# One decoder layer: gated short convolution, windowed pooling, RMS norms, projections

A Trainium2 kernel in Tile, and a series of changes to it. Each change is traced through the code, then its result is given.

The kernel keeps 1056 tokens (1024 prompt, 32 sample) in transposed layout in three column groups of 352. Each fp32 operand of the projections, the pool product and the output product is split into a high and a low F32R part, so that one product is three TensorE passes into a PSUM bank. The row factor R = 1/rms is formed from column sums of squares and applied when VectorE evacuates the projections. A manual schedule covers the first three projections and the first column group of the fourth; after it each projection feeds the convolution or pooling branch, and the split results in `mix` feed the output product. Rows 0 to 639 leave through `out_tail` in row layout and columns 640 to 1055 through `chan_tail` in channel layout, while Tile's slots and dependency tracking order engines and DMAs.

## The reference

~~~python
import jax, jax.numpy as jnp
from jax import lax
import numpy as np
D_MODEL = 1024
BATCH = 1
SEQ = 1024
DEPTH = 1
DEC_BATCH = 8
DEC_SEQ = 4
PAST_LEN = 8192
PAGE_SIZE = 128
D_MIX = D_MODEL
D_CONV = D_MIX // 2
CONV_HEADS = 8
D_POOL = D_MIX - D_CONV
POOL_WINDOWS = (2, 4, 8, 16)
N_POOL_GROUPS = len(POOL_WINDOWS)
POOL_GC = D_POOL // N_POOL_GROUPS
POOL_MAX = max(POOL_WINDOWS)
CONV_W = 3
D_IN = 4 * D_CONV + 2 * D_POOL
EPS = 1e-6
kernel_name = "hymba_conv_pool_decoder_step"
def _rmsnorm(x, g):
    xf = x.astype(jnp.float32)
    r = lax.rsqrt(jnp.mean(xf * xf, axis=-1, keepdims=True) + EPS)
    return (xf * r).astype(x.dtype) * g
def _mixer(h, conv_buf, pool_buf, n_past, w_in, conv_w, pool_w, pool_scale, w_out):
    bsz, s, _ = h.shape
    proj = jnp.einsum('bsd,de->bse', h, w_in)
    b_g, c_g, u, z_a, v, z_b = jnp.split(
        proj, [D_CONV, 2 * D_CONV, 3 * D_CONV, 4 * D_CONV, 4 * D_CONV + D_POOL], axis=-1)
    cu = c_g * u
    up = jnp.concatenate([conv_buf.astype(cu.dtype), cu], axis=1)
    yc = conv_w[0] * up[:, 0:s]
    for k in range(1, CONV_W):
        yc = yc + conv_w[k] * up[:, k:k + s]
    y_a = b_g * yc * jax.nn.silu(z_a)
    new_conv = up[:, -(CONV_W - 1):]
    vp = jnp.concatenate([pool_buf.astype(v.dtype), v], axis=1)
    vpf = vp.astype(jnp.float32)
    cs = jnp.concatenate([jnp.zeros((bsz, 1, D_POOL), jnp.float32),
                          jnp.cumsum(vpf, axis=1)], axis=1)
    cs_end = cs[:, POOL_MAX:POOL_MAX + s]
    pos = n_past + jnp.arange(s, dtype=jnp.int32) + 1
    means = []
    for gi, w in enumerate(POOL_WINDOWS):
        sl = slice(gi * POOL_GC, (gi + 1) * POOL_GC)
        wsum = cs_end[..., sl] - cs[:, POOL_MAX - w:POOL_MAX - w + s, sl]
        cnt = jnp.minimum(pos, w).astype(jnp.float32)[None, :, None]
        means.append(wsum / cnt)
    mean = jnp.concatenate(means, axis=-1)
    pooled = (mean - v.astype(jnp.float32)).astype(v.dtype)
    pooled = pooled.reshape(bsz, s, N_POOL_GROUPS, POOL_GC)
    pooled = jnp.einsum('bsgc,gcd->bsgd', pooled, pool_w).reshape(bsz, s, D_POOL)
    y_b = pooled * pool_scale * jax.nn.silu(z_b)
    new_pool = vp[:, -(POOL_MAX - 1):]
    y = jnp.einsum('bse,ed->bsd', jnp.concatenate([y_a, y_b], axis=-1), w_out)
    return y, new_conv, new_pool
def setup_inputs(seed: int = 0) -> dict:
    key = jax.random.key(seed)
    ks = jax.random.split(key, 12)
    f32 = jnp.float32
    x_prompt = jax.random.normal(ks[0], (BATCH, SEQ, D_MODEL), f32)
    x_sample = jax.random.normal(ks[1], (DEC_BATCH, DEC_SEQ, D_MODEL), f32)
    state_conv = jax.random.normal(ks[2], (DEPTH, DEC_BATCH, CONV_W - 1, D_CONV), f32)
    state_pool = jax.random.normal(ks[3], (DEPTH, DEC_BATCH, POOL_MAX - 1, D_POOL), f32)
    norm_g = 1.0 + 0.02 * jax.random.normal(ks[4], (DEPTH, D_MODEL), f32)
    w_in = jax.random.normal(ks[5], (DEPTH, D_MODEL, D_IN), f32) * D_MODEL ** -0.5
    conv_w = jax.random.normal(ks[6], (DEPTH, CONV_W, D_CONV), f32) * CONV_W ** -0.5
    pool_w = jax.random.normal(ks[7], (DEPTH, N_POOL_GROUPS, POOL_GC, POOL_GC), f32) * POOL_GC ** -0.5
    pool_scale = 1.0 + 0.02 * jax.random.normal(ks[8], (DEPTH, D_POOL), f32)
    w_out = jax.random.normal(ks[9], (DEPTH, D_MIX, D_MODEL), f32) * D_MIX ** -0.5
    final_g = 1.0 + 0.02 * jax.random.normal(ks[10], (D_MODEL,), f32)
    return {"x_prompt": x_prompt, "x_sample": x_sample,
            "state_conv": state_conv, "state_pool": state_pool,
            "norm_g": norm_g, "w_in": w_in, "conv_w": conv_w, "pool_w": pool_w,
            "pool_scale": pool_scale, "w_out": w_out, "final_g": final_g}
def reference(x_prompt, x_sample, state_conv, state_pool, norm_g, w_in, conv_w, pool_w,
              pool_scale, w_out, final_g):
    hp, hs = x_prompt, x_sample
    zero_conv = jnp.zeros((BATCH, CONV_W - 1, D_CONV), x_prompt.dtype)
    zero_pool = jnp.zeros((BATCH, POOL_MAX - 1, D_POOL), x_prompt.dtype)
    conv_p, pool_p, conv_s, pool_s = [], [], [], []
    for l in range(DEPTH):
        yp, ncp, npp = _mixer(_rmsnorm(hp, norm_g[l]), zero_conv, zero_pool, 0,
                              w_in[l], conv_w[l], pool_w[l], pool_scale[l], w_out[l])
        ys, ncs, nps = _mixer(_rmsnorm(hs, norm_g[l]), state_conv[l], state_pool[l], PAST_LEN,
                              w_in[l], conv_w[l], pool_w[l], pool_scale[l], w_out[l])
        hp = hp + yp
        hs = hs + ys
        conv_p.append(ncp); pool_p.append(npp); conv_s.append(ncs); pool_s.append(nps)
    y_prompt = _rmsnorm(hp, final_g)
    y_sample = _rmsnorm(hs, final_g)
    new_state_conv_p = jnp.stack(conv_p, axis=0)
    new_state_pool_p = jnp.stack(pool_p, axis=0)
    new_state_conv_s = jnp.stack(conv_s, axis=0)
    new_state_pool_s = jnp.stack(pool_s, axis=0)
    return (y_prompt, y_sample, new_state_conv_p, new_state_pool_p, new_state_conv_s, new_state_pool_s)
_drawn_inputs = setup_inputs
def setup_inputs(seed=0):
    import zlib
    import numpy as np
    out = dict(_drawn_inputs(seed))
    spreads = {}
    factors = {}
    for name, (base, spread) in spreads.items():
        noise = np.random.default_rng([zlib.crc32(name.encode()), seed]).standard_normal(out[name].shape)
        drawn = base * np.exp(spread * noise) if base else spread * noise
        out[name] = __import__('jax').numpy.asarray(drawn.astype(out[name].dtype))
    for name, factor in factors.items():
        out[name] = (out[name] * factor).astype(out[name].dtype)
    return out
~~~

## The kernel

This version passes the check below.

~~~python
from contextlib import ExitStack
import concourse.bass as bass
import concourse.tile as tile
from concourse import mybir
from concourse._compat import with_exitstack
F32 = mybir.dt.float32
F32R = mybir.dt.float32r
AF = mybir.ActivationFunctionType
ALU = mybir.AluOpType
P = 128
D = 1024
KD = D // P
SEQ = 1024
NB, NS = 8, 4
NSAMP = NB * NS
TOK = SEQ + NSAMP
NT = 3
TN = TOK // NT
NG = 4
NJ = 4
TAPS = 3
PM = 16
NWARM = 9
EPS = 1e-6
NF = 3
M_ORDER = [("v", 0), ("zb", 0), ("zb", 1), ("v", 1), ("v", 2), ("zb", 2), ("v", 3), ("zb", 3)]
M_ORDER += [(q, j) for j in range(NJ) for q in ("c", "u", "za", "b")]
M_BASE = {"b": 0, "c": 512, "u": 1024, "za": 1536, "v": 2048, "zb": 2560}
E_ORDER = [4, 5, 6, 7, 0, 1, 2, 3]
WF = NF * P + 1
NTT = 5
T0 = NTT * P
TC = TOK - T0
C_CW = 0
C_PS = C_CW + TAPS * NJ
C_CNT = C_PS + NG
C_FG = C_CNT + PM
C_ALL = C_FG + KD
@with_exitstack
def trunk(ctx, tc, xt, xres, xct, w_first, w_in, w_out, pool_w, par, fg, sconv, spool,
          yt, yc_out, nconv_p, npool_p, nconv_s, npool_s):
    nc = tc.nc
    cst = ctx.enter_context(tc.tile_pool(name="cst", bufs=1))
    big = ctx.enter_context(tc.tile_pool(name="big", bufs=8))
    wp = ctx.enter_context(tc.tile_pool(name="wp", bufs=3))
    tp = ctx.enter_context(tc.tile_pool(name="tp", bufs=6))
    sm = ctx.enter_context(tc.tile_pool(name="sm", bufs=4))
    ps = ctx.enter_context(tc.tile_pool(name="ps", bufs=8, space=bass.MemoryType.PSUM))
    cols = [slice(n * TN, (n + 1) * TN) for n in range(NT)]
    def tmp(name):
        return tp.tile([P, TOK], F32, tag="tmp", name=name)
    def bank(name):
        return ps.tile([P, 512], F32, tag="ps", name=name)
    xraw = [big.tile([P, 6, TN], F32, tag="mix", name=f"xraw_{i}") for i in range(4)]
    def x_of(n, k, m=1):
        q = n * KD + k
        return xraw[q // 6][:, q % 6:q % 6 + m, :]
    def load_x(n, k, m):
        nc.sync.dma_start(x_of(n, k, m), xt[:, n * KD + k:n * KD + k + m, :])
    wfraw = {}
    def load_wf(k, m):
        if k % 2 == 0:
            pool, tag = (wp, "wraw") if k < 6 else (tp, "tmp")
            t = pool.tile([P, 2, WF], F32, tag=tag, name=f"wfraw_{k}")
            wfraw[k], wfraw[k + 1] = t[:, 0, :], t[:, 1, :]
            wfraw[k, 2] = t
        dst = wfraw[k, 2] if m == 2 else wfraw[k].rearrange("p (o c) -> p o c", o=1)
        nc.sync.dma_start(dst, w_first[:, k:k + m, :])
    for k, m in ((0, 1), (1, 1), (2, 1), (3, 1), (4, 2), (6, 2)):
        load_wf(k, m)
        load_x(0, k, m)
    load_x(1, 0, 4)
    load_x(1, 4, 4)
    wraw = {}
    def load_w(i):
        t = wp.tile([P, KD, P], F32, tag="wraw", name=f"wraw_{i}")
        nc.sync.dma_start(t, w_in[:, i - NF])
        wraw[i] = t
    load_x(2, 0, 2)
    load_x(2, 2, 6)
    load_w(NF)
    eps = cst.tile([P, 1], F32, name="eps")
    nc.vector.memset(eps, EPS)
    warm = cst.tile([P, 1], F32, name="warm")
    nc.scalar.activation(warm[:, 0:1], eps, AF.Sqrt)
    ones = cst.tile([P, P], F32, name="ones")
    nc.vector.memset(ones, 1.0)
    onesr = cst.tile([P, P], F32R, name="onesr")
    nc.vector.tensor_copy(onesr, ones)
    part = cst.tile([P, C_ALL], F32, name="part")
    nc.sync.dma_start(part, par)
    pwraw = wp.tile([P, NG, P], F32, tag="wraw", name="pwraw")
    nc.sync.dma_start(pwraw, pool_w)
    scb = cst.tile([P, NJ, 6 * NB], F32, name="scb")
    nc.sync.dma_start(scb[:, :, 0:2 * NB], sconv)
    spb = cst.tile([P, NG, 19 * NB], F32, name="spb")
    nc.sync.dma_start(spb[:, :, 0:15 * NB], spool)
    fgt = cst.tile([P, D], F32, name="fgt")
    nc.sync.dma_start(fgt, fg.partition_broadcast(P))
    vb = cst.tile([P, PM + TOK], F32, name="vb")
    nc.vector.memset(vb[:, 0:PM], 0.0)
    up = vb[:, PM - 2:]
    ncp = cst.tile([P, NJ, 2], F32, name="ncp")
    npp = cst.tile([P, NG, PM - 1], F32, name="npp")
    R = cst.tile([P, TOK], F32, name="R")
    R2 = cst.tile([P, TOK], F32, name="R2")
    def split(dst, src):
        nc.scalar.activation(dst[:, 0], src, AF.Copy)
        nc.vector.tensor_tensor(dst[:, 1], src, dst[:, 0].bitcast(F32), op=ALU.subtract)
    wfirst = [big.tile([P, 2, 2, NF * P], F32R, tag="mix", name=f"wf_{i}") for i in range(KD // 2)]
    wt = {}
    def w_of(i, a, k):
        if i < NF:
            return wfirst[k // 2][:, a, k % 2, i * P:(i + 1) * P]
        return wt[i][:, a, k, :]
    def split_w(i):
        t = wp.tile([P, 2, KD, P], F32R, tag="wt", name=f"wt_{i}")
        split(t, wraw.pop(i))
        wt[i] = t
    xs = [big.tile([P, 2, TOK], F32R, tag="x", name=f"x_{k}") for k in range(KD)]
    gain = cst.tile([P, KD], F32, name="gain")
    def prep_x(n, k):
        c = cols[n]
        src = x_of(n, k)[:, 0, :]
        gk = wfraw[k][:, NF * P:] if n == 0 else gain[:, k:k + 1]
        nc.scalar.activation(xs[k][:, 0, c], src, AF.Copy, scale=gk)
        nc.vector.scalar_tensor_tensor(
            xs[k][:, 1, c], src, gk, xs[k][:, 0, c].bitcast(F32), op0=ALU.mult, op1=ALU.subtract)
    def prep_first(k):
        w = wfirst[k // 2][:, :, k % 2, :]
        split(w, wfraw[k][:, :NF * P])
        prep_x(0, k)
        nc.vector.tensor_copy(gain[:, k:k + 1], wfraw[k][:, NF * P:])
    acc = tmp("acc")
    def norm_x(n):
        for k in range(0, KD, 2):
            norm_pair(n, k)
    def norm_pair(n, k):
        c = cols[n]
        if True:
            sq = tp.tile([P, 2, TN], F32, tag="tmp", name=f"sq_{n}_{k}")
            nc.scalar.activation(sq, x_of(n, k, 2), AF.Square)
            if k == 0:
                nc.gpsimd.tensor_tensor(acc[:, c], sq[:, 0], sq[:, 1], op=ALU.add)
            else:
                nc.gpsimd.tensor_tensor(sq[:, 0], sq[:, 0], sq[:, 1], op=ALU.add)
                nc.gpsimd.tensor_tensor(acc[:, c], acc[:, c], sq[:, 0], op=ALU.add)
    def sums_row(sums, name, whole=False):
        w = sums.shape[1]
        pt = bank(f"pr_{name}")[:, :w]
        if whole:
            nc.tensor.matmul(pt, ones, sums, start=True, stop=True)
        else:
            two = tp.tile([P, 2, TC], F32R, tag="tmp", name=f"two_{name}")[:, :, :w]
            split(two, sums)
            for a in (1, 0):
                nc.tensor.matmul(pt, onesr, two[:, a], start=a == 1, stop=a == 0)
        return pt
    def rows_rsqrt(out, pt, name):
        t = tp.tile([P, 512], F32, tag="tmp", name=f"rt_{name}")[:, :pt.shape[1]]
        nc.scalar.activation(t, pt, AF.Sqrt, scale=1.0 / D, bias=eps[:, 0:1])
        nc.vector.reciprocal(out, t)
        yield
        nc.vector.scalar_tensor_tensor(t, pt, D * EPS, out, op0=ALU.add, op1=ALU.mult)
        yield
        nc.vector.tensor_tensor(t, t, out, op=ALU.mult)
        yield
        nc.vector.tensor_scalar(t, t, -0.5 / D, 1.5, op0=ALU.mult, op1=ALU.add)
        yield
        nc.vector.tensor_tensor(out, out, t, op=ALU.mult)
    pm = {}
    def product(i, n, k, a, b, start, stop):
        nc.tensor.matmul(pm[i, n], w_of(i, a, k), xs[k][:, b, cols[n]], start=start, stop=stop)
    def project(i, n):
        pm[i, n] = bank(f"pm_{i}_{n}")[:, :TN]
        seq = [(k, a, b) for k in range(KD) for a, b in ((0, 1), (1, 0))]
        seq += [(k, 0, 0) for k in range(KD)]
        for s, (k, a, b) in enumerate(seq):
            product(i, n, k, a, b, s == 0, s == len(seq) - 1)
    def project_first(n, k):
        if k == 0:
            for i in range(NF):
                pm[i, n] = bank(f"pm_{i}_{n}")[:, :TN]
        for s, (a, b) in enumerate(((0, 0), (1, 0), (0, 1))):
            for i in range(NF):
                product(i, n, k, a, b, k == 0 and s == 0, k == KD - 1 and s == 2)
    def evac1(i, n, out, in1):
        nc.vector.tensor_tensor(out[:, cols[n]], pm[i, n], in1[:, cols[n]], op=ALU.mult)
    def evac(i, out, in1):
        for n in range(NT):
            evac1(i, n, out, in1)
    mix = []
    def finish_mix(m, name):
        t = big.tile([P, 2, TOK], F32R, tag="mix", name=name)
        split(t, m)
        mix.append(t)
    def silu(z):
        nc.scalar.activation(z, z, AF.Silu)
        return z
    pooled = {}
    szb = {}
    def after_v(g):
        w = 2 << g
        nc.scalar.copy(spb[:, g, 15 * NB:], vb[:, PM + SEQ:])
        nc.scalar.copy(npp[:, g, :], vb[:, PM + SEQ - 15:PM + SEQ])
        a, sa = vb, spb[:, g, :]
        bufs = [tp.tile([P, PM + SEQ], F32, tag="tmp", name=f"win_{g}_{z}") for z in range(min(g + 1, 2))]
        sbufs = [sm.tile([P, 19 * NB], F32, tag="swin", name=f"swin_{g}_{z}") for z in range(min(g + 1, 2))]
        st = 0
        for l in range(g + 1):
            s = 1 << l
            lo2 = 2 * s
            o, so = bufs[l % 2], sbufs[l % 2]
            nc.vector.tensor_tensor(o[:, lo2:], a[:, lo2:PM + SEQ], a[:, lo2 - s:PM + SEQ - s], op=ALU.add)
            st += s
            nc.vector.tensor_tensor(so[:, st * NB:], sa[:, st * NB:], sa[:, (st - s) * NB:(19 - s) * NB], op=ALU.add)
            a, sa = o, so
        pl = tmp(f"pl_{g}")
        nc.vector.scalar_tensor_tensor(pl[:, 0:SEQ], a[:, PM:], 1.0 / w, vb[:, PM:PM + SEQ],
                                       op0=ALU.mult, op1=ALU.subtract)
        nc.vector.scalar_tensor_tensor(pl[:, SEQ:], sa[:, 15 * NB:], 1.0 / w, spb[:, g, 15 * NB:],
                                       op0=ALU.mult, op1=ALU.subtract)
        e = w - 1
        ft = sm.tile([P, PM], F32, tag="first", name=f"first_{g}")
        nc.vector.tensor_tensor(ft[:, :e], a[:, PM:PM + e], part[:, C_CNT:C_CNT + e], op=ALU.mult)
        nc.vector.tensor_tensor(pl[:, 0:e], ft[:, :e], vb[:, PM:PM + e], op=ALU.subtract)
        t = big.tile([P, 2, TOK], F32R, tag="mix", name=f"pooled_{g}")
        split(t, pl)
        pooled[g] = t
    def pool_linear(g):
        m = tmp(f"yb_{g}")
        for n in range(NT):
            pt = bank(f"pp_{g}_{n}")
            for s, (a, b) in enumerate(((0, 1), (1, 0), (0, 0))):
                nc.tensor.matmul(pt[:, :TN], pws[:, a, g, :], pooled[g][:, b, cols[n]],
                                 start=(s == 0), stop=(s == 2))
            nc.vector.scalar_tensor_tensor(m[:, cols[n]], pt[:, :TN], part[:, C_PS + g:C_PS + g + 1],
                                           szb[g][:, cols[n]], op0=ALU.mult, op1=ALU.mult)
        finish_mix(m, f"mixb_{g}")
    keep = {}
    def after_a(q, j, i):
        if q == "c":
            keep["t"] = tmp(f"t_{j}")
            evac(i, keep["t"], R2)
        elif q == "u":
            evac(i, up[:, 2:], keep["t"])
            nc.scalar.copy(scb[:, j, 2 * NB:], up[:, 2 + SEQ:])
            nc.scalar.copy(ncp[:, j, :], up[:, SEQ:SEQ + 2])
            yc = tmp(f"yc_{j}")
            cw = [part[:, C_CW + 4 * t + j:C_CW + 4 * t + j + 1] for t in range(TAPS)]
            nc.scalar.activation(yc[:, :SEQ], up[:, 0:SEQ], AF.Copy, scale=cw[0])
            nc.scalar.activation(yc[:, SEQ:], scb[:, j, 0:NSAMP], AF.Copy, scale=cw[0])
            for t in (1, 2):
                nc.vector.scalar_tensor_tensor(yc[:, :SEQ], up[:, t:t + SEQ], cw[t], yc[:, :SEQ],
                                               op0=ALU.mult, op1=ALU.add)
                nc.vector.scalar_tensor_tensor(yc[:, SEQ:], scb[:, j, t * NB:t * NB + NSAMP], cw[t],
                                               yc[:, SEQ:], op0=ALU.mult, op1=ALU.add)
            nc.vector.tensor_tensor(yc, yc, R, op=ALU.mult)
            keep["yc"] = yc
        elif q == "za":
            z = tmp(f"sza_{j}")
            evac(i, z, R)
            silu(z)
            nc.vector.tensor_tensor(z, z, keep["yc"], op=ALU.mult)
            keep["z"] = z
        else:
            m = tmp(f"ya_{j}")
            evac(i, m, keep["z"])
            finish_mix(m, f"mixa_{j}")
    def after(i):
        q, j = M_ORDER[i]
        if q == "v":
            evac(i, vb[:, PM:], R)
            after_v(j)
        elif q == "zb":
            szb[j] = tmp(f"szb_{j}")
            evac(i, szb[j], R)
            silu(szb[j])
        else:
            after_a(q, j, i)
    szb[0], szb[1] = tmp("szb_0"), tmp("szb_1")
    heads = [vb[:, PM:], szb[0], szb[1]]
    pws = cst.tile([P, 2, NG, P], F32R, name="pws")
    ET = mybir.EngineType
    wz = tp.tile([P, 512], mybir.dt.bfloat16, tag="tmp", name="wz")
    nc.vector.memset(wz, 0.0)
    pw = bank("warm")
    for _ in range(NWARM):
        nc.tensor.matmul(pw, wz[:, 0:P], wz, start=True, stop=True)
    def scale_rows(n, fill=()):
        fill = iter(fill)
        for _ in rows_rsqrt(R[:, cols[n]], pr[n], f"{n}"):
            f = next(fill, None)
            if f:
                f()
        for f in fill:
            f()
        for i in range(NF):
            evac1(i, n, heads[i], R)
    pr = {}
    with tc.manual_schedule(engines={ET.PE, ET.Activation, ET.DVE, ET.Pool}):
        for k in range(KD):
            prep_first(k)
            project_first(0, k)
        for k in range(KD):
            prep_x(1, k)
            if k % 2:
                norm_pair(0, k - 1)
        for k in range(KD):
            project_first(1, k)
            if k == 4:
                pr[0] = sums_row(acc[:, cols[0]], "0", whole=True)
        for k in range(6):
            prep_x(2, k)
            if k % 2:
                norm_pair(1, k - 1)
        def last_x(k):
            prep_x(2, k)
            if k % 2:
                norm_pair(1, k - 1)
        scale_rows(0, [lambda k=k: last_x(k) for k in (6, 7)])
        split_w(NF)
        project(0, 2)
        project(1, 2)
        norm_x(2)
        pr[1] = sums_row(acc[:, cols[1]], "1")
        scale_rows(1)
        project(2, 2)
        split(pws, pwraw)
        project(NF, 0)
        pr[2] = sums_row(acc[:, cols[2]], "2")
        scale_rows(2)
        nc.scalar.activation(R2, R, AF.Square)
    load_w(NF + 1)
    project(NF, 1)
    project(NF, 2)
    split_w(NF + 1)
    after_v(0)
    silu(szb[0])
    silu(szb[1])
    after(NF)
    NM = len(M_ORDER)
    wo = {}
    def load_wo(k):
        t = wp.tile([P, KD, P], F32, tag="wraw", name=f"woraw_{k}")
        nc.sync.dma_start(t, w_out[:, k].rearrange("p (a b) -> p a b", b=P))
        return t
    def split_wo(k, pool, tag):
        t = pool.tile([P, 2, D], F32R, tag=tag, name=f"wo_{k}")
        split(t, load_wo(k).rearrange("p a b -> p (a b)"))
        wo[k] = t
    linear_after = {NF + 1: 0, NF + 2: 1, NF + 4: 2, NF + 6: 3}
    for i in range(NF + 1, NM):
        if i + 1 < NM:
            load_w(i + 1)
        for n in range(NT):
            project(i, n)
        if i + 1 < NM:
            split_w(i + 1)
        else:
            split_wo(0, wp, "wt")
            split_wo(1, wp, "wt")
        after(i)
        if i in linear_after:
            pool_linear(linear_after[i])
    nc.sync.dma_start(npool_p, npp)
    nc.sync.dma_start(npool_s, spb[:, :, 4 * NB:])
    nc.sync.dma_start(nconv_p, ncp)
    nc.sync.dma_start(nconv_s, scb[:, :, 4 * NB:])
    for k in range(2, KD):
        split_wo(k, big, "x")
    PASSES = ((1, 0), (0, 1), (0, 0))
    zt = {}
    for t in range(NTT):
        zt[t] = tp.tile([P, D], F32, tag="tmp", name=f"zt_{t}")
        nc.sync.dma_start(zt[t], xres[t * P:(t + 1) * P])
    def pieces(t):
        cut = (0, 512, 768, 1024) if t == NTT - 1 else (0, 512, 1024)
        return [(slice(a, b), bank(f"po_{t}_{a}")[:, :b - a]) for a, b in zip(cut, cut[1:])]
    def out_mm(c, pt, t, k):
        for s, (a, b) in enumerate(PASSES):
            nc.tensor.matmul(pt, mix[k][:, b, t * P:(t + 1) * P], wo[k][:, a, c],
                             start=(k == 0 and s == 0), stop=(k == KD - 1 and s == 2))
    def out_tail(t, pcs):
        z = zt[t]
        last = t == NTT - 1
        ss = sm.tile([P, 3], F32, tag="ss", name=f"ss_{t}")
        for i, (c, pt) in enumerate(pcs):
            nc.vector.tensor_tensor(z[:, c], pt, z[:, c], op=ALU.add)
            nc.scalar.activation(pt, z[:, c], AF.Square, accum_out=ss[:, i:i + 1])
        rest = sm.tile([P, 2], F32, tag="rest", name=f"rest_{t}")
        if len(pcs) == 3:
            nc.vector.tensor_tensor(rest[:, 1:2], ss[:, 0:1], ss[:, 1:2], op=ALU.add)
        head = rest[:, 1:2] if len(pcs) == 3 else ss[:, 0:1]
        nc.vector.tensor_scalar(rest[:, 0:1], head, 1.0 / D, EPS, op0=ALU.mult, op1=ALU.add)
        nc.vector.tensor_scalar(rest[:, 1:2], rest[:, 0:1], -0.5, None, op0=ALU.mult)
        if last:
            for j, (c, _) in enumerate(pcs):
                eng = nc.gpsimd if j == len(pcs) - 1 else nc.vector
                eng.tensor_tensor(z[:, c], z[:, c], fgt[:, c], op=ALU.mult)
        i = len(pcs) - 1
        s1 = sm.tile([P, 1], F32, tag="s1", name=f"s1_{t}")
        nc.scalar.activation(s1, ss[:, i:i + 1], AF.Sqrt, scale=1.0 / D, bias=rest[:, 0:1])
        h = sm.tile([P, 1], F32, tag="h", name=f"h_{t}")
        nc.vector.scalar_tensor_tensor(h, ss[:, i:i + 1], -0.5 / D, rest[:, 1:2], op0=ALU.mult, op1=ALU.add)
        r = sm.tile([P, 1], F32, tag="r", name=f"r_{t}")
        u = sm.tile([P, 1], F32, tag="u", name=f"u_{t}")
        nc.vector.reciprocal(r, s1)
        nc.vector.tensor_scalar(u, r, r[:, 0:1], h[:, 0:1], op0=ALU.mult, op1=ALU.mult)
        nc.vector.scalar_tensor_tensor(r, u, 1.5, r, op0=ALU.add, op1=ALU.mult)
        rows = slice(t * P, (t + 1) * P)
        if last:
            H = 640
            nc.vector.tensor_scalar(z[:, :H], z[:, :H], r[:, 0:1], None, op0=ALU.mult)
            nc.scalar.activation(z[:, H:], z[:, H:], AF.Copy, scale=r[:, 0:1])
            nc.sync.dma_start(yt[rows, :H], z[:, :H])
            nc.scalar.dma_start(yt[rows, H:], z[:, H:])
        else:
            nc.vector.scalar_tensor_tensor(z, z, r[:, 0:1], fgt, op0=ALU.mult, op1=ALU.mult)
            nc.sync.dma_start(yt[rows], z)
    zc = {}
    def load_zc(d, m, tag):
        t = wp.tile([P, m, TC], F32, tag=tag, name=f"zc_{d}")
        nc.sync.dma_start(t, xct[:, d:d + m, :])
        for q in range(m):
            zc[d + q] = t[:, q, :]
        zc[d, m] = t
    first = [0, 1, 2]
    pcs = {t: pieces(t) for t in first}
    for k in range(KD):
        for t in first:
            for c, pt in pcs[t]:
                out_mm(c, pt, t, k)
    load_zc(0, 4, "wt")
    load_zc(4, 2, "wraw")
    load_zc(6, 2, "wraw")
    for t in first:
        out_tail(t, pcs[t])
    accc = R2[:, :TC]
    for d in range(KD):
        pt = bank(f"pc_{d}")[:, :TC]
        for k in range(KD):
            for s, (a, b) in enumerate(PASSES):
                nc.tensor.matmul(pt, wo[k][:, a, d * P:(d + 1) * P], mix[k][:, b, T0:],
                                 start=(k == 0 and s == 0), stop=(k == KD - 1 and s == 2))
        nc.vector.tensor_tensor(zc[d], pt, zc[d], op=ALU.add)
        if d == 0:
            nc.scalar.activation(accc, zc[d], AF.Square)
        else:
            nc.scalar.activation(pt, zc[d], AF.Square)
            nc.vector.tensor_tensor(accc, pt, accc, op=ALU.add)
    def chan_tail():
        rc = R[:, :TC]
        for _ in rows_rsqrt(rc, sums_row(accc, "c"), "c"):
            pass
        for d0, m in ((0, 4), (4, 2), (6, 2)):
            for d in range(d0, d0 + m):
                nc.vector.scalar_tensor_tensor(zc[d], zc[d], part[:, C_FG + d:C_FG + d + 1], rc,
                                               op0=ALU.mult, op1=ALU.mult)
            nc.sync.dma_start(yc_out[:, d0:d0 + m, :], zc[d0, m])
    for t in range(len(first), NTT):
        p2 = pieces(t)
        for i, (c, pt) in enumerate(p2):
            for k in range(KD):
                out_mm(c, pt, t, k)
            if t == len(first) and i == 0:
                chan_tail()
        out_tail(t, p2)
_INS = [
    ("xt", (P, NT * KD, TN)), ("xres", (T0, D)), ("xct", (P, KD, TC)), ("w_first", (P, KD, WF)),
    ("w_in", (P, len(M_ORDER) - NF, KD, P)),
    ("w_out", (P, KD, D)), ("pool_w", (P, NG, P)), ("par", (P, C_ALL)), ("fg", (D,)),
    ("sconv", (P, NJ, 2 * NB)), ("spool", (P, NG, 15 * NB)),
]
_OUTS = [
    ("yt", (T0, D)), ("yc", (P, KD, TC)), ("nconv_p", (P, NJ, 2)), ("npool_p", (P, NG, PM - 1)),
    ("nconv_s", (P, NJ, 2 * NB)), ("npool_s", (P, NG, 15 * NB)),
]
def _lay_out(x_prompt, x_sample, state_conv, state_pool, norm_g, w_in, conv_w, pool_w,
             pool_scale, w_out, final_g):
    import numpy as np
    f = lambda a: np.asarray(a, dtype=np.float32)
    x = np.concatenate([f(x_prompt)[0], f(x_sample).transpose(1, 0, 2).reshape(NSAMP, D)], axis=0)
    xt = x.reshape(NT, TN, KD, P).transpose(3, 0, 2, 1).reshape(P, NT * KD, TN)
    xct = x[T0:].reshape(TC, KD, P).transpose(2, 1, 0)
    w = f(w_in)[0]
    wi = np.stack([
        w[:, M_BASE[q] + i * P:M_BASE[q] + (i + 1) * P].reshape(KD, P, P).transpose(1, 0, 2)
        for q, i in M_ORDER], axis=1)
    wf = np.concatenate([wi[:, :NF].transpose(0, 2, 1, 3).reshape(P, KD, NF * P),
                         f(norm_g)[0].reshape(KD, P).T[:, :, None]], axis=2)
    wo = f(w_out)[0].reshape(KD, P, D)[E_ORDER].transpose(1, 0, 2)
    par = np.concatenate([
        f(conv_w)[0].reshape(TAPS * NJ, P).T,
        f(pool_scale)[0].reshape(NG, P).T,
        np.broadcast_to((1.0 / np.arange(1, PM + 1)).astype(np.float32), (P, PM)),
        f(final_g).reshape(KD, P).T,
    ], axis=1)
    sc = f(state_conv)[0].reshape(NB, 2, NJ, P).transpose(3, 2, 1, 0).reshape(P, NJ, 2 * NB)
    sp = f(state_pool)[0].reshape(NB, 15, NG, P).transpose(3, 2, 1, 0).reshape(P, NG, 15 * NB)
    arrays = dict(xt=xt, xres=x[:T0], xct=xct, w_first=wf, w_in=wi[:, NF:], w_out=wo, pool_w=f(pool_w)[0].transpose(1, 0, 2), par=par,
                  fg=f(final_g), sconv=sc, spool=sp)
    return {f"in_{n}_dram": np.ascontiguousarray(arrays[n]) for n, _ in _INS}
def _give_back(r):
    import numpy as np
    yt, yc, ncp, npp, ncs, nps = (np.asarray(r[f"out_{n}_dram"]) for n, _ in _OUTS)
    c = np.ascontiguousarray
    y = np.concatenate([yt, yc.transpose(2, 1, 0).reshape(TC, D)], axis=0)
    return (
        c(y[:SEQ].reshape(1, SEQ, D)),
        c(y[SEQ:].reshape(NS, NB, D).transpose(1, 0, 2)),
        c(ncp.transpose(2, 1, 0).reshape(1, 1, 2, NJ * P)),
        c(npp.transpose(2, 1, 0).reshape(1, 1, 15, NG * P)),
        c(ncs.reshape(P, NJ, 2, NB).transpose(3, 2, 1, 0).reshape(1, NB, 2, NJ * P)),
        c(nps.reshape(P, NG, 15, NB).transpose(3, 2, 1, 0).reshape(1, NB, 15, NG * P)),
    )
def kernel(**inputs):
    import concourse.bacc as _bacc
    from concourse.bass_utils import run_bass_kernel_spmd as _run
    arrays = _lay_out(**inputs)
    nc = _bacc.Bacc("TRN2", target_bir_lowering=False, num_devices=1, dynamic_dma_scratch_size=1024)
    args = [nc.dram_tensor(f"in_{n}_dram", s, F32, kind="ExternalInput").ap() for n, s in _INS]
    args += [nc.dram_tensor(f"out_{n}_dram", s, F32, kind="ExternalOutput").ap() for n, s in _OUTS]
    with tile.TileContext(nc) as tc:
        trunk(tc, *args)
    r = _run(nc, [arrays], core_ids=[0])
    return _give_back(r.results[0])
~~~

## The check

Each version is built for the chip and then run in the instruction-level simulator with its race detector on. The run must end, and the outputs must be finite and agree with the reference within bounds. A version can fail by a data race (a PSUM bank conflict among them), a semaphore race, a deadlock, NaN or inf, wrong values, a read of memory that it has not written, or a refusal by the build. The simulator fills memory that was never written with NaN and refuses most reads of bytes that still belong to an earlier tile. Tile gives a tile its slot at its first write; tiles of one tag take their slots in the order in which the code first writes them, while other ready work may be reordered; a deadlock over slots is found when the kernel is built.

## Change 1, to the kernel above

~~~diff
--- before.py
+++ after.py
@@ -282,11 +282,6 @@
     heads = [vb[:, PM:], szb[0], szb[1]]
     pws = cst.tile([P, 2, NG, P], F32R, name="pws")
     ET = mybir.EngineType
-    wz = tp.tile([P, 512], mybir.dt.bfloat16, tag="tmp", name="wz")
-    nc.vector.memset(wz, 0.0)
-    pw = bank("warm")
-    for _ in range(NWARM):
-        nc.tensor.matmul(pw, wz[:, 0:P], wz, start=True, stop=True)
     def scale_rows(n, fill=()):
         fill = iter(fill)
         for _ in rows_rsqrt(R[:, cols[n]], pr[n], f"{n}"):
~~~

The change deletes the wz tile, its memset, the PSUM bank pw and the NWARM matmuls that run on it before the manual schedule. Two things are to be checked: whether no later instruction depends on wz, pw or what those matmuls left in PSUM, and whether the remaining tiles of tags tmp and ps still obtain their slots in code order without a wait that cannot end.

The names `wz` and `pw` stand only in the five deleted lines: the memset writes `wz`, and the loop reads it and writes `pw`. The matmuls that remain open their own sums: `project_first` passes `k == 0 and s == 0` as start for each of its three banks, `project` passes `s == 0`, and the first sums row has `start=True`. A `[P, 512]` F32 tile is one 2 KiB bank. The Trainium skill, page "PSUM — Partial Sum Buffer", states that such a first matmul clears the bank's written bits in its quadrants and overwrites, so older PSUM contents do not enter.

Tag ps now runs pm_0_0 to pm_2_0, pm_0_1 to pm_2_1, pr_0, pm_0_2: eight banks. pm_1_2 waits for `scale_rows(0)`, which reads pr_0 and evacuates the first three, all written by earlier matmuls.

Tag tmp runs wfraw_6, sq_0_0, acc, sq_0_2, sq_0_4, sq_0_6: six slots. sq_1_0 follows the last read of wfraw_6 in `prep_first(7)`. Both waits end on earlier work.

Verdict: it passes the check.

Result: the version passed the check.

## Change 2, to the kernel above

~~~diff
--- before.py
+++ after.py
@@ -51,6 +51,11 @@
         return tp.tile([P, TOK], F32, tag="tmp", name=name)
     def bank(name):
         return ps.tile([P, 512], F32, tag="ps", name=name)
+    wz = tp.tile([P, 512], mybir.dt.bfloat16, tag="tmp", name="wz")
+    nc.gpsimd.memset(wz, 0.0)
+    pw = bank("warm")
+    for _ in range(NWARM):
+        nc.tensor.matmul(pw, wz[:, 0:P], wz, start=True, stop=True)
     xraw = [big.tile([P, 6, TN], F32, tag="mix", name=f"xraw_{i}") for i in range(4)]
     def x_of(n, k, m=1):
         q = n * KD + k
~~~

The change adds a group of NWARM matmuls on a wz tile zeroed by nc.gpsimd at the top of the kernel, leaving the existing group in place. Two things are to be checked: whether the two tiles named wz and the two banks named warm stay separate tiles, and whether the additional tmp and ps tiles leave every later tile of those tags a slot that becomes free.

Each `tp.tile` call and each `bank` call returns a new tile; the tag selects the slots, and the name is a label. The first nine matmuls are issued with the first `wz` and `pw` objects before the later lines rebind those Python names. The first group therefore waits on `nc.gpsimd.memset` and the second on `nc.vector.memset`. Every one of these matmuls has `start=True, stop=True` and overwrites its own bank, so the two groups share no tile.

Tag tmp is first written in the order first wz, wfraw_6, second wz, sq_0_0, acc, sq_0_2, which is six slots. sq_0_4 takes the slot of the first wz, whose readers are nine matmuls that need only the gpsimd memset.

Tag ps is written in the order warm, warm, pm_0_0 to pm_2_0, pm_0_1 to pm_2_1, which is eight banks. pr_0 and pm_0_2 take the two warm banks, whose matmuls need only the two memsets. pm_1_2 takes a bank evacuated by `scale_rows(0)`, which reads pr_0 and the finished first group, all written by earlier matmuls.

Verdict: it passes the check.

Result: the version passed the check.

## Change 3, to the kernel above

~~~diff
--- before.py
+++ after.py
@@ -20,7 +20,7 @@
 NJ = 4
 TAPS = 3
 PM = 16
-NWARM = 9
+NWARM = 8
 EPS = 1e-6
 NF = 3
 M_ORDER = [("v", 0), ("zb", 0), ("zb", 1), ("v", 1), ("v", 2), ("zb", 2), ("v", 3), ("zb", 3)]
@@ -51,6 +51,11 @@
         return tp.tile([P, TOK], F32, tag="tmp", name=name)
     def bank(name):
         return ps.tile([P, 512], F32, tag="ps", name=name)
+    wz = tp.tile([P, 512], mybir.dt.bfloat16, tag="tmp", name="wz")
+    nc.gpsimd.memset(wz, 0.0)
+    pw = bank("warm")
+    for _ in range(NWARM):
+        nc.tensor.matmul(pw, wz[:, 0:P], wz, start=True, stop=True)
     xraw = [big.tile([P, 6, TN], F32, tag="mix", name=f"xraw_{i}") for i in range(4)]
     def x_of(n, k, m=1):
         q = n * KD + k
@@ -282,11 +287,6 @@
     heads = [vb[:, PM:], szb[0], szb[1]]
     pws = cst.tile([P, 2, NG, P], F32R, name="pws")
     ET = mybir.EngineType
-    wz = tp.tile([P, 512], mybir.dt.bfloat16, tag="tmp", name="wz")
-    nc.vector.memset(wz, 0.0)
-    pw = bank("warm")
-    for _ in range(NWARM):
-        nc.tensor.matmul(pw, wz[:, 0:P], wz, start=True, stop=True)
     def scale_rows(n, fill=()):
         fill = iter(fill)
         for _ in rows_rsqrt(R[:, cols[n]], pr[n], f"{n}"):
@@ -328,11 +328,11 @@
         project(2, 2)
         split(pws, pwraw)
         project(NF, 0)
+        project(NF, 1)
         pr[2] = sums_row(acc[:, cols[2]], "2")
         scale_rows(2)
         nc.scalar.activation(R2, R, AF.Square)
     load_w(NF + 1)
-    project(NF, 1)
     project(NF, 2)
     split_w(NF + 1)
     after_v(0)
@@ -395,9 +395,11 @@
         nc.vector.tensor_scalar(rest[:, 0:1], head, 1.0 / D, EPS, op0=ALU.mult, op1=ALU.add)
         nc.vector.tensor_scalar(rest[:, 1:2], rest[:, 0:1], -0.5, None, op0=ALU.mult)
         if last:
-            for j, (c, _) in enumerate(pcs):
-                eng = nc.gpsimd if j == len(pcs) - 1 else nc.vector
-                eng.tensor_tensor(z[:, c], z[:, c], fgt[:, c], op=ALU.mult)
+            for c, _ in pcs[:-1]:
+                nc.vector.tensor_tensor(z[:, c], z[:, c], fgt[:, c], op=ALU.mult)
+            G, H = 384, pcs[-1][0].start
+            zg = tp.tile([P, D - H], F32, tag="tmp", name="zg")
+            nc.gpsimd.tensor_tensor(zg, z[:, H:], fgt[:, H:], op=ALU.mult)
         i = len(pcs) - 1
         s1 = sm.tile([P, 1], F32, tag="s1", name=f"s1_{t}")
         nc.scalar.activation(s1, ss[:, i:i + 1], AF.Sqrt, scale=1.0 / D, bias=rest[:, 0:1])
@@ -410,11 +412,11 @@
         nc.vector.scalar_tensor_tensor(r, u, 1.5, r, op0=ALU.add, op1=ALU.mult)
         rows = slice(t * P, (t + 1) * P)
         if last:
-            H = 640
-            nc.vector.tensor_scalar(z[:, :H], z[:, :H], r[:, 0:1], None, op0=ALU.mult)
-            nc.scalar.activation(z[:, H:], z[:, H:], AF.Copy, scale=r[:, 0:1])
-            nc.sync.dma_start(yt[rows, :H], z[:, :H])
-            nc.scalar.dma_start(yt[rows, H:], z[:, H:])
+            nc.vector.tensor_scalar(z[:, :G], z[:, :G], r[:, 0:1], None, op0=ALU.mult)
+            nc.scalar.activation(z[:, G:H], z[:, G:H], AF.Copy, scale=r[:, 0:1])
+            nc.vector.tensor_scalar(z[:, H:], zg, r[:, 0:1], None, op0=ALU.mult)
+            nc.sync.dma_start(yt[rows, :G], z[:, :G])
+            nc.scalar.dma_start(yt[rows, G:], z[:, G:])
         else:
             nc.vector.scalar_tensor_tensor(z, z, r[:, 0:1], fgt, op0=ALU.mult, op1=ALU.mult)
             nc.sync.dma_start(yt[rows], z)
~~~

The change moves the warm-up to the top with eight matmuls, brings project(NF, 1) into the manual schedule, and forms the last row tile's final columns through a new tile zg. Two things are to be checked: whether the ps banks suffice for pm[NF, 1] before pr[2] and scale_rows(2), and whether zg gets a tmp slot and every yt column is scaled exactly once.

`project(NF, 1)` reads wt[3], written by `split_w(NF)`, and `cols[1]` of `xs`, written by `prep_x(1, k)`; both stand earlier. Before it, pm_0_1 to pm_2_1, pm_0_2, pm_1_2, pr_1, pm_2_2 and pm_3_0 can hold all eight banks. pm_3_1 then waits for `scale_rows(1)`, which reads pr_1 and evacuates the three `cols[1]` banks from matmuls already ahead on PE. That frees four, and with pm_3_1 and pr_2 six of eight are in use when `scale_rows(2)` reads.

At the end, tag tmp holds zt_0 to zt_4 in five slots and two_c in the sixth. rt_c and zg take slots of zt_0 to zt_2, released by `nc.sync.dma_start(yt[rows], z)` in the first three `out_tail` calls, which precede `chan_tail()`.

For the last tile H is 768 and G is 384. fgt multiplies 0:512 and 512:768 on vector and 768:1024 into zg. r multiplies 0:384, 384:768 and, from zg, 768:1024. The DMAs carry 0:384 and 384:1024. Each column is scaled once.

Verdict: it passes the check.

Result: the version passed the check.

## Change 4, on top of change 3

~~~diff
--- before.py
+++ after.py
@@ -51,11 +51,6 @@
         return tp.tile([P, TOK], F32, tag="tmp", name=name)
     def bank(name):
         return ps.tile([P, 512], F32, tag="ps", name=name)
-    wz = tp.tile([P, 512], mybir.dt.bfloat16, tag="tmp", name="wz")
-    nc.gpsimd.memset(wz, 0.0)
-    pw = bank("warm")
-    for _ in range(NWARM):
-        nc.tensor.matmul(pw, wz[:, 0:P], wz, start=True, stop=True)
     xraw = [big.tile([P, 6, TN], F32, tag="mix", name=f"xraw_{i}") for i in range(4)]
     def x_of(n, k, m=1):
         q = n * KD + k
~~~

The change removes the early wz tile, its nc.gpsimd memset, the bank pw and the NWARM matmuls, so the kernel has no warm-up matmuls. Two things are to be checked: whether every PSUM accumulation starts correctly without the earlier writes to pw, and whether the tmp and ps tiles used in the manual schedule still get slots whose release does not depend on later work.

The sums open with their own start flag: `k == 0 and s == 0` in `project_first`, `out_mm` and the pc loop, `s == 0` in `project` and `pool_linear`, and `start=a == 1` or `start=True` in `sums_row`. Each sum has a `bank` of 512 F32 to itself. On the page "PSUM — Partial Sum Buffer" the Trainium skill says the first flagged matmul clears the bits over its whole bank and overwrites, so no sum needs an earlier write.

In ps, pm_0_0 to pm_2_0, pm_0_1 to pm_2_1, pr_0 and pm_0_2 fill eight banks. pm_1_2 waits for `scale_rows(0)`, fed by pr_0. Later pm_3_1 waits for `scale_rows(1)`, fed by pr_1. Both sums stand on PE ahead of the matmul that waits.

In tmp, wfraw_6, sq_0_0, acc, sq_0_2, sq_0_4, sq_0_6 fill six slots. wfraw_6 ends in `prep_first(7)` and each sq at its gpsimd add. Once acc, szb_0 and szb_1 are held, three slots rotate among sq, two and rt tiles, each released by operations that precede the next tile.

Verdict: it passes the check.

Result: the version passed the check.

## Change 5, to the kernel above

~~~diff
--- before.py
+++ after.py
@@ -436,7 +436,7 @@
     load_zc(6, 2, "wraw")
     for t in first:
         out_tail(t, pcs[t])
-    accc = R2[:, :TC]
+    accc = cst.tile([P, TC], F32, name="accc")
     for d in range(KD):
         pt = bank(f"pc_{d}")[:, :TC]
         for k in range(KD):
@@ -451,8 +451,7 @@
             nc.vector.tensor_tensor(accc, pt, accc, op=ALU.add)
     def chan_tail():
         rc = R[:, :TC]
-        for _ in rows_rsqrt(rc, sums_row(accc, "c"), "c"):
-            pass
+        rows_rsqrt(rc, accc, "c")
         for d0, m in ((0, 4), (4, 2), (6, 2)):
             for d in range(d0, d0 + m):
                 nc.vector.scalar_tensor_tensor(zc[d], zc[d], part[:, C_FG + d:C_FG + d + 1], rc,
~~~

The change gives accc its own cst tile and replaces the loop over rows_rsqrt on sums_row(accc, "c") with a direct call on accc. Two things are to be checked: whether the call rows_rsqrt(rc, accc, "c") issues the instructions that fill rc before zc is scaled, and whether the sums passed to it cover all D channels on every partition.

`rows_rsqrt` contains `yield`, so it is a Python generator function: calling it returns a generator, and its body runs only when iterated. `scale_rows` iterates it with a `for`. The new line `rows_rsqrt(rc, accc, "c")` drops the generator, so no Sqrt, reciprocal or correction is issued and nothing in `chan_tail` writes `rc`.

`rc` is `R[:, :TC]`, with TC = 1056 - 640 = 416. It still holds the input-norm factors that `scale_rows(0)` and `scale_rows(1)` wrote for tokens 0 to 415. The `scalar_tensor_tensor` in `chan_tail` multiplies zc for tokens 640 to 1055 by them, so token 640 + q gets the input factor of token q instead of its own final factor. The bytes are written and finite, but prompt rows 640 to 1023 and all 32 sample rows are wrong.

The argument holds a second fault: `accc` sums eight squares per partition over d, and the ones-matmul of `sums_row` that added the 128 partitions is gone. It is not reached, because the body that would read `accc` never runs.

Verdict: it gives wrong values.

Result: the version gave wrong values.

~~~text
output 0 (1, 1024, 1024): relative error 9.383e-02 (under 2e-2 is asked for); farthest at (0, 1010, 881): -4.6209516525268555 for -3.5499186515808105
output 1 (8, 4, 1024): relative error 1.575e-01 (under 2e-2 is asked for); farthest at (7, 1, 534): -4.7735514640808105 for -3.889159679412842
output 2 (1, 1, 2, 512): relative error 5.891e-07 (under 2e-2 is asked for); farthest at (0, 0, 0, 78): 3.883289098739624 for 3.8832926750183105
output 3 (1, 1, 15, 512): relative error 4.326e-07 (under 2e-2 is asked for); farthest at (0, 0, 2, 158): 2.0429794788360596 for 2.0429773330688477
output 4 (1, 8, 2, 512): relative error 6.134e-07 (under 2e-2 is asked for); farthest at (0, 0, 0, 102): 7.986812114715576 for 7.986805438995361
[cut]
~~~

## Change 6, to the kernel above

~~~diff
--- before.py
+++ after.py
@@ -407,12 +407,13 @@
         u = sm.tile([P, 1], F32, tag="u", name=f"u_{t}")
         nc.vector.reciprocal(r, s1)
         nc.vector.tensor_scalar(u, r, r[:, 0:1], h[:, 0:1], op0=ALU.mult, op1=ALU.mult)
-        nc.vector.scalar_tensor_tensor(r, u, 1.5, r, op0=ALU.add, op1=ALU.mult)
+        nc.vector.tensor_scalar(u, u, -0.5, 1.5, op0=ALU.mult, op1=ALU.add)
+        nc.vector.tensor_tensor(r, r, u, op=ALU.mult)
         rows = slice(t * P, (t + 1) * P)
         if last:
-            H = 640
+            H = 576
+            nc.scalar.activation(z[:, H:], z[:, H:], AF.Copy, scale=r[:, 0:1])
             nc.vector.tensor_scalar(z[:, :H], z[:, :H], r[:, 0:1], None, op0=ALU.mult)
-            nc.scalar.activation(z[:, H:], z[:, H:], AF.Copy, scale=r[:, 0:1])
             nc.sync.dma_start(yt[rows, :H], z[:, :H])
             nc.scalar.dma_start(yt[rows, H:], z[:, H:])
         else:
~~~

The change splits the last update of r in out_tail into a tensor_scalar on u and a multiply, and for the last tile sets H to 576 and issues the scalar-engine part first. Two things are to be checked: whether the factor multiplied into r equals the Newton correction given the sign and scale h puts into u, and whether both parts cover each z column once before its DMA.

`rest[:, 1:2]` is -0.5 times (head/D + EPS), and h adds the last piece's sum times -0.5/D. With m = mean square + EPS, h is -0.5·m. The line for u computes r·r·h, so u = -0.5·m·r², close to -0.5 because r is already near 1/sqrt(m). The Newton factor is 1.5 - 0.5·m·r², which is u + 1.5, near 1.

The new `tensor_scalar(u, u, -0.5, 1.5, ...)` multiplies by -0.5 a second time: 1.5 + 0.25·m·r², near 1.75. `tensor_tensor(r, r, u, ...)` then makes r 1.75 times too large. `out_tail` runs for all five row tiles, so rows 0 to 639 of yt come out 1.75 times too large, while columns 640 to 1055 go through `chan_tail` and keep their own factor.

On the last tile H is 576: scalar writes z[:, 576:], vector writes z[:, :576], and the two DMAs use the same cut. The parts are disjoint and together cover all 1024 columns once, so that place holds and the factor decides.

Verdict: it gives wrong values.

Result: the version gave wrong values.

~~~text
output 0 (1, 1024, 1024): relative error 5.929e-01 (under 2e-2 is asked for); farthest at (0, 627, 150): -8.503022193908691 for -4.858872890472412
output 1 (8, 4, 1024): relative error 4.543e-07 (under 2e-2 is asked for); farthest at (3, 3, 410): 1.130858063697815 for 1.1308557987213135
output 2 (1, 1, 2, 512): relative error 5.891e-07 (under 2e-2 is asked for); farthest at (0, 0, 0, 78): 3.883289098739624 for 3.8832926750183105
output 3 (1, 1, 15, 512): relative error 4.326e-07 (under 2e-2 is asked for); farthest at (0, 0, 2, 158): 2.0429794788360596 for 2.0429773330688477
output 4 (1, 8, 2, 512): relative error 6.134e-07 (under 2e-2 is asked for); farthest at (0, 0, 0, 102): 7.986812114715576 for 7.986805438995361
[cut]
~~~

## Change 7, to the kernel above

~~~diff
--- before.py
+++ after.py
@@ -60,8 +60,7 @@
     wfraw = {}
     def load_wf(k, m):
         if k % 2 == 0:
-            pool, tag = (wp, "wraw") if k < 6 else (tp, "tmp")
-            t = pool.tile([P, 2, WF], F32, tag=tag, name=f"wfraw_{k}")
+            t = wp.tile([P, 2, WF], F32, tag="wraw", name=f"wfraw_{k}")
             wfraw[k], wfraw[k + 1] = t[:, 0, :], t[:, 1, :]
             wfraw[k, 2] = t
         dst = wfraw[k, 2] if m == 2 else wfraw[k].rearrange("p (o c) -> p o c", o=1)
~~~

The change allocates all four wfraw tiles from wp under tag wraw, so wfraw_6 no longer takes a tmp slot. Two things are to be checked: whether the wraw slot wfraw_6 needs is released by reads that do not depend on any load queued behind it on nc.sync, and whether wraw_3 and pwraw, which follow under the same tag, get slots under the manual schedule's order.

Tag wraw has three slots, taken by wfraw_0, wfraw_2 and wfraw_4. On nc.sync the load of wfraw_6 is the eleventh DMA, behind the weight and x loads for k = 0 to 5. It waits for wfraw_0, whose readers are the splits, `gk` uses and gain copies of `prep_first(0)` and `prep_first(1)`. Those need wfraw_0's two halves and x chunks 0 and 1, the first four DMAs. They write `wfirst` and `xs`; the four xraw and four wf tiles fit the eight mix slots, and the eight x tiles fit theirs.

wraw_3 comes next and takes wfraw_2's slot after `prep_first(2)` and `prep_first(3)`. pwraw takes wfraw_4's after `prep_first(4)` and `prep_first(5)`. Their inputs are among the first ten DMAs. `prep_first(6)` and `prep_first(7)` need wfraw_6 and the x load directly after it, both ahead of wraw_3. wfraw_6 is 2·385·4 = 3080 bytes per partition, within the 4096 of a `[P, KD, P]` slot.

Verdict: it passes the check.

Result: the version passed the check.
